# A change to a kernel

A Trainium2 kernel in raw Bass. Each change is traced through the code before it is run; then its result is given, and at the end why.

## The inputs

From the reference program:

~~~python
D_MODEL = 1024
BATCH = 1
SEQ = 128
DEPTH = 1
DEC_BATCH = 1
DEC_SEQ = 1024
PAST_LEN = 256
GRID_W = 64
GLA_HEADS = 4
GLA_DV = (D_MODEL // 2) // GLA_HEADS
GLA_DK = GLA_DV // 2
GLA_GATE_RANK = 16
GLA_GATE_NORM = 16.0
GLA_CHUNK = 64
HEAD_DIM = 64
ATT_HEADS = (D_MODEL // 2) // HEAD_DIM
KV_HEADS = ATT_HEADS // 4
Q_BLOCK = 128
ROPE_THETA = 10000.0
ROPE_AXIS_PAIRS = HEAD_DIM // 4
N_EXPERTS = 32
TOP_K = 4
EXPERT_FF = D_MODEL
SWIGLU_LIMIT = 7.0
SWIGLU_ALPHA = 1.702
RMS_EPS = 1e-6
SPLIT_SIZES = (GLA_HEADS * GLA_DK, GLA_HEADS * GLA_DK, GLA_HEADS * GLA_DV, GLA_HEADS * GLA_DV,
               GLA_GATE_RANK, GLA_GATE_RANK,
               ATT_HEADS * HEAD_DIM, KV_HEADS * HEAD_DIM, KV_HEADS * HEAD_DIM)
D_IN = sum(SPLIT_SIZES)
D_MIX = GLA_HEADS * GLA_DV + ATT_HEADS * HEAD_DIM
kernel_name = "hybrid_gla_gqa_moe_diffusion_step"
~~~

The reference program's inputs, by name, type and shape:

~~~text
x_prompt: float32 [1, 128, 1024]
x_sample: float32 [1, 1024, 1024]
c: float32 [1, 1024]
cache_k: float32 [1, 1, 256, 2, 64]
cache_v: float32 [1, 1, 256, 2, 64]
state_gla_fwd: float32 [1, 1, 4, 64, 128]
state_gla_bwd: float32 [1, 1, 4, 64, 128]
c_ctx: float32 [1024]
w_ada: float32 [1, 1024, 6144]
b_ada: float32 [1, 6144]
norm_mix: float32 [1, 1024]
w_in: float32 [1, 1024, 2336]
w_gate_f: float32 [1, 16, 256]
b_gate_f: float32 [1, 256]
w_gate_b: float32 [1, 16, 256]
b_gate_b: float32 [1, 256]
gla_norm: float32 [1, 128]
q_norm: float32 [1, 64]
k_norm: float32 [1, 64]
w_out: float32 [1, 1024, 1024]
norm_ffn: float32 [1, 1024]
w_router: float32 [1, 1024, 32]
b_router: float32 [1, 32]
w_gu: float32 [1, 32, 1024, 2048]
b_gu: float32 [1, 32, 2048]
w_down: float32 [1, 32, 1024, 1024]
b_down: float32 [1, 32, 1024]
final_norm: float32 [1024]
~~~

## The kernel

This version passes the check below. Parts that the changes do not touch are left out, as marked.

~~~python
import concourse.bass as bass
from concourse import mybir
from contextlib import ExitStack, contextmanager
P = 128
class Chain:
    def __init__(self, eng, sem):
        self.eng, self.sem, self.base, self.n = eng, sem, 0, 0
    def start(self, base=0):
        self.base, self.n = base, 0
    def link(self, ins):
        ins.then_inc(self.sem, 1)
        self.n += 1
        self.eng.wait_ge(self.sem, self.base + self.n)
def trunk_kernel(nc, t_in, t_out):
    F32, I32, U32 = mybir.dt.float32, mybir.dt.int32, mybir.dt.uint32
    ALU, ACT, AX = mybir.AluOpType, mybir.ActivationFunctionType, mybir.AxisListType
    ds = bass.ds
    DM = t_in["x_sample"].shape[2]
    KT = DM // P
# ... lines 20 to 24 left out
    NH, GH, DV = 8, 4, P
# ... lines 26 to 28 left out
    NE = t_in["w_router"].shape[2]
    TOPK = 4
    FF = t_in["w_down"].shape[2]
# ... lines 32 to 37 left out
    CHUNKS = 6
    RAW_SLOTS = 4
    HI_AHEAD, LO_AHEAD = 4, 3
    MAX_TILES = TOK * TOPK // P + NE
    hid = lambda name, shape, dt=F32: nc.dram_tensor(name, shape, dt, kind="Internal").ap()
    mod_d = hid("mod_rows", (2, 6, DM))
    x1_d = hid("x_after_mixing", (TOK, DM))
    h2_d = hid("expert_inputs", (TOK + PADS, DM))
    moe_d = hid("expert_sums", (TOK + PADS, DM))
    list_d = hid("expert_lists", (NE * LISTW, 2), I32)
# ... lines 48 to 56 left out
    with ctx:
# ... lines 58 to 61 left out
        def sem(name):
            if name not in sems:
                sems[name] = nc.alloc_semaphore(name=name)
            return sems[name]
# ... lines 66 to 77 left out
        def ar(at, n, rows=P, r0=0):
            assert at + n <= W
            return AR[r0:r0 + rows, at:at + n]
# ... lines 81 to 85 left out
        qaT = r3(ar(13824, 4 * TOK), 4)
        kaT = ar(18432, TOK + NC * P)
        va = r3(ar(19840, (NT + NC) * P), NT + NC)
        lrT = ar(21248, TOK, 2 * RANK)
        w_in = r3(ar(22400, KT * DIN), KT)
        xs = [ar(41088 + DM * i, DM) for i in range(2)]
        hT = [ar(43136 + DM * i, DM) for i in range(2)]
        mA = [ar(45184, DM), ar(46208, DM)]
        mAc = [ar(21248, DM), ar(44160, DM)]
        xjunk = ar(47232, H).bitcast(mybir.dt.bfloat16)
        sq = ar(47744, 640)
        qks = ar(48384, 512)
        sg = ar(48896, 512)
        qn = ar(49408, 640)
        qw = ar(50048, 640)
# ... lines 101 to 109 stand in the diff
            so[0] += n
            return small[0:rows, so[0] - n:so[0]]
        RING_A = [r3(ar(4608 + 4096 * i, 4096), KT) for i in range(3)]
        crow = ar(0, P, 2 * KT)
        scT = ar(52936, 2 * KT)
        sgc = ar(144, 2 * KT)
        brow = ar(512, 2048, 2)
        mrow = ar(2560, 2048, 2)
        nrow = ar(16896, DM, 2)
        D = ar(22400, 4 * TOK).rearrange("p (d q t) -> p d q t", d=2, q=2)
        RING_B = [r3(ar(27008 + 4096 * i, 4096), KT) for i in range(3)]
        ab = [ar(41088 + TOK * i, TOK) for i in range(2)]
        lg = [ar(43392 + TOK * i, TOK) for i in range(2)]
        pre = ar(45696, TOK)
# ... lines 124 to 131 left out
        S = r3(ar(36224, H), 4)
        St = r3(ar(36736, H), 4)
        seen = ar(37248, H).bitcast(I32)
# ... lines 135 to 141 left out
        on = ar(44672, H)
# ... lines 143 to 147 left out
        w_out = r3(ar(27008, KT * DM), KT)
        mE = [[ar(3 * DM * c + DM * i, DM) for i in range(3)] for c in range(2)]
        xr = ar(41472, DM)
        mixs = ar(42496, DM)
        x1 = ar(43520, DM)
        h2 = ar(44544, DM)
        mixT = ar(45568, DM)
        h2T = ar(46592, DM)
        junkE = ar(47616, H).bitcast(mybir.dt.bfloat16)
        w_rt = r3(ar(48128, KT * NE), KT)
        zeros = ar(49984, DM)
        spares = r3(ar(51072, TOPK * NE), TOPK)
        BF = mybir.dt.bfloat16
        raw = [ar(at, 4096) for at in (13824, 17920, 22016, 9728)]
        parts = [ar(26112 + 4096 * i, 4096).bitcast(BF) for i in range(CHUNKS)]
        w_hi, w_lo = [w[:, 0:4096] for w in parts], [w[:, 4096:8192] for w in parts]
        xg, xT, gw, uw, actT, yo = (ar(DM * i, DM) for i in range(6))
        act = uw
        xT_hi, xT_lo = xT.bitcast(BF)[:, 0:DM], xT.bitcast(BF)[:, DM:2 * DM]
# ... lines 167 to 172 stand in the diff
        fn = ar(6 * DM, DM)
        yf = [ar(7 * DM + DM * i, DM) for i in range(2)]
        WG = ar(51072, 2 * 2 * P, 2 * RANK).rearrange("p (d c) -> p d c", d=2)
        upper = ar(52680, P)
        ones = ar(52808, P)
        negh = sm(10)
        ss, msq, rstd = sm(1), sm(1), sm(1)
        ssq, vq, rq = sm(10), sm(10), sm(10)
        so4, vo4, ro4 = sm(4), sm(4), sm(4)
        vecs = sm(3 * 4 * NT).rearrange("p (k u g) -> p k u g", k=3, u=4)
        bgate = sm(4)
        mx, nmx, rs, rrs = sm(8), sm(8), sm(8), sm(8)
        top8, idxf, exg, gates = sm(8), sm(8), sm(4), sm(4)
        top8i = sm(8).bitcast(U32)
# ... lines 187 to 189 left out
        logit, brt, picked, pickedsum, place, expert, spare = (sm(NE) for _ in range(7))
        tokid = sm(NT)
        cnti, ntl, tstartf = sm(NE).bitcast(I32), sm(NE), sm(NE)
        tstart = sm(NE + 1).bitcast(I32)
        tlast = sm(NE).bitcast(I32)
        listed, held, current = sm(2).bitcast(I32), sm(2), sm(2)
# ... lines 196 to 200 left out
        def wait(eng, sem_, value):
            eng.wait_ge(sem_, value)
            if not isinstance(value, int):
                eng.wait_ge(sem("ident_in"), 16)
        def settle(eng, steps):
            eng.sem_inc(sem(steps), 1)
        with stage("const_set norms_in pads_out modc_in modl_in w_in_in x_in0 x_in1 rope_in1") as block:
            @block.sync
            def _(sp):
                sp.dma_start(crow[0:KT, :], t_in["c"][0].rearrange("(j p) -> j p", p=P)).then_inc(sem("cond_in"), 16)
                sp.dma_start(crow[KT:2 * KT, :], t_in["c_ctx"].rearrange("(j p) -> j p", p=P)).then_inc(sem("cond_in"), 16)
                sp.dma_start(ident, t_in["ident"]).then_inc(sem("ident_in"), 16)
# ... lines 213 to 226 left out
            def _(act):
# ... lines 228 to 234 left out
                act.dma_start(gn, spread(t_in["gla_norm"][0])).then_inc(sem("norms_in"), 16)
# ... lines 236 to 264 left out
            def _(pe):
                pe.wait_ge(sem("cond_in"), 32)
                pe.wait_ge(sem("ident_in"), 16)
                nc.tensor.transpose(bank(7, 2 * KT), crow, ident[0:2 * KT, 0:2 * KT]).then_inc(sem("condT_made"), 1)
# ... lines 269 to 275 left out
        with stage("const_set pads_out") as block:
            def tiles(eng, body):
                body(0, 0, 1, False)
                with eng.Fori(0, NS // 2) as i:
                    body(i * 2 + 1, 1, i + 1, True)
                    body(i * 2 + 2, 0, i + 2, True)
            @block.sync
            def _(sp):
                def load(g, slot, src_tile):
                    wait(sp, sem("x_transposed"), g - 1)
                    sp.dma_start(xs[slot], x_lat[ds(src_tile * P, P), :]).then_inc(sem(f"x_in{slot}"), 16)
                    wait(sp, sem("rotated"), g - 1)
                    sp.dma_start(rope[slot], t_in["rope"][ds(src_tile * P, P), :]).then_inc(sem(f"rope_in{slot}"), 16)
# ... lines 289 to 292 left out
                with sp.Fori(0, NS // 2 - 1) as i:
                    load(i * 2 + 2, 0, i * 2 + 1)
                    load(i * 2 + 3, 1, i * 2 + 2)
                load(NS, 0, NS - 1)
# ... lines 297 to 299 left out
            def _(act):
                act.wait_ge(sem("x_in0"), 16)
                nc.scalar.activation(xjunk, xs[0], ACT.Square, accum_out=ss).then_inc(sem("x_squared"), 1)
                def body(g, b, n, latent):
                    nb, nn = 1 - b, (n if b == 0 else n + 1)
                    wait(act, sem(f"x_in{nb}"), nn * 16)
                    wait(act, sem("x_normed"), g + 1)
                    nc.scalar.activation(xjunk, xs[nb], ACT.Square, accum_out=ss).then_inc(sem("x_squared"), 1)
                    wait(act, sem("proj_qb"), g + 1)
                    wait(act, sem("rotated"), g)
                    nc.scalar.activation(sq[:, 0:H], bank(2), ACT.Square).then_inc(sem("qb_squared"), 1)
                    wait(act, sem("proj_kv"), g + 1)
                    wait(act, sem("lr_transposed"), g)
                    nc.scalar.activation(lrs, bank(3, 32), ACT.Copy).then_inc(sem("lr_staged"), 1)
                    nc.scalar.activation(va[:, ds(g, 1), :], bank(3, P, 32 + P).unsqueeze(1), ACT.Copy).then_inc(sem("va_kept"), 1)
                    nc.scalar.activation(sq[:, H:H + P], bank(3, P, 32), ACT.Square).then_inc(sem("kb_squared"), 1)
                    wait(act, sem("x_transposed"), g + 2)
                    wait(act, sem("proj_ga"), g)
                    nc.scalar.activation(hT[nb], PS[:, 0:DM], ACT.Copy).then_inc(sem("hT_ready"), 1)
                    wait(act, sem("proj_qk"), g + 1)
                    wait(act, sem("qk_transposed"), g)
                    nc.scalar.activation(qks, bank(4), ACT.Copy).then_inc(sem("qk_staged"), 1)
                    wait(act, sem("qk_transposed"), g + 1)
                    nc.scalar.activation(qkT[:, :, ds(g * P, P)], r3(bank(7), 4), ACT.Copy).then_inc(sem("qkT_kept"), 1)
                    wait(act, sem("proj_ga"), g + 1)
                    wait(act, sem("ga_kept"), g)
                    nc.scalar.activation(sg, bank(6), ACT.Sigmoid).then_inc(sem("ga_sig"), 1)
                    wait(act, sem("lr_transposed"), g + 1)
                    nc.scalar.activation(kaT[:, ds(g * P, P)], bank(7, P), ACT.Copy)
                    nc.scalar.activation(lrT[:, ds(g * P, P)], PS[0:32, 7 * H + P:7 * H + 2 * P], ACT.Copy).then_inc(sem("lrT_kept"), 1)
                act.wait_ge(sem("x_transposed"), 1)
                nc.scalar.activation(hT[0], PS[:, 0:DM], ACT.Copy).then_inc(sem("hT_ready"), 1)
                tiles(act, body)
            @block.gpsimd
            def _(pool):
# ... lines 335 to 340 left out
                def body(g, b, n, latent):
                    norm_x(g + 2)
                    wait(pool, sem("qk_mean"), g + 1)
                    nc.gpsimd.tensor_tensor(rq, vq, negh, ALU.pow).then_inc(sem("qk_rstd"), 1)
                    wait(pool, sem("qk_scaled"), g + 1)
                    wait(pool, sem("rotated"), g)
                    for lo, m, half in ((0, NH, 0), (H, NKV, 1)):
                        nc.gpsimd.tensor_tensor(r3(qw[:, lo:lo + m * HD], m), r3(qn[:, lo:lo + m * HD], m),
                                                nw[:, half * HD:half * HD + HD].unsqueeze(1).broadcast_to([P, m, HD]),
                                                ALU.mult).then_inc(sem("qk_weighted"), 1)
                    if latent:
                        wait(pool, sem("qk_weighted"), g * 2 + 2)
                        wait(pool, sem(f"rope_in{b}"), (n if b else n - 1) * 16)
                        S2 = rope[b][:, HD:2 * HD]
                        pairs = lambda ap, o: ap.rearrange("p (h c two) -> p h c two", h=NH + NKV, two=2)[:, :, :, o]
                        for o in range(2):
                            nc.gpsimd.tensor_tensor(pairs(qn, o), pairs(qw, 1 - o),
                                                    S2.rearrange("p (c two) -> p c two", two=2)[:, :, o].unsqueeze(1)
                                                    .broadcast_to([P, NH + NKV, HD // 2]),
                                                    ALU.mult).then_inc(sem("swapped"), 1)
                    wait(pool, sem("ga_kept"), g + 1)
                    gg = ga_all[:, ds(g, 1), :].rearrange("p a (h c) -> p (a h) c", h=GH)
                    nc.gpsimd.tensor_tensor(gg, gg, gn.unsqueeze(1).broadcast_to([P, GH, DV]), ALU.mult).then_inc(sem("ga_done"), 1)
                tiles(pool, body)
            @block.vector
            def _(dve):
# ... lines 367 to 370 left out
                def norm_x(g, slot, nload, mods):
                    wait(dve, sem("x_squared"), g + 1)
                    nc.vector.tensor_scalar(msq, ss, 1.0 / DM, EPS, ALU.mult, ALU.add).then_inc(sem("x_mean"), 1)
# ... lines 374 to 379 left out
                def body(g, b, n, latent):
                    own.start(g * 3 if latent else 1)
                    norm_x(g + 1, 1 - b, None, mA)
                    wait(dve, sem("kb_squared"), g + 1)
                    own.link(nc.vector.tensor_reduce(ssq, r3(sq, NH + NKV), AX.X, ALU.add))
                    nc.vector.tensor_scalar(vq, ssq, 1.0 / HD, EPS, ALU.mult, ALU.add).then_inc(sem("qk_mean"), 1)
                    wait(dve, sem("qk_rstd"), g + 1)
                    nc.vector.tensor_tensor(r3(qn[:, 0:H], NH), r3(bank(2), NH), bc(rq[:, 0:NH], HD), ALU.mult).then_inc(sem("q_scaled"), 1)
                    nc.vector.tensor_tensor(r3(qn[:, H:H + P], NKV), r3(bank(3, P, 32), NKV), bc(rq[:, NH:NH + NKV], HD),
                                            ALU.mult).then_inc(sem("qk_scaled"), 1)
                    if latent:
                        C2 = rope[b][:, 0:HD]
                        wait(dve, sem("qk_weighted"), g * 2 + 2)
                        wait(dve, sem(f"rope_in{b}"), (n if b else n - 1) * 16)
                        own.link(nc.vector.tensor_tensor(r3(sq, NH + NKV), r3(qw, NH + NKV),
                                                         C2.unsqueeze(1).broadcast_to([P, NH + NKV, HD]), ALU.mult))
                        wait(dve, sem("swapped"), g * 2)
                        wait(dve, sem("lr_transposed"), g)
                        dve.wait_ge(sem("out_kv"), 32)
                        nc.vector.tensor_tensor(by_head(qr, "r v"), by_head(sq, "v r"), by_head(qn, "v r"), ALU.add)
                        nc.vector.tensor_tensor(qr[:, H:H + P], sq[:, H:H + P], qn[:, H:H + P], ALU.add).then_inc(sem("rotated"), 1)
                    else:
                        dve.wait_ge(sem("qk_weighted"), 2)
                        nc.vector.tensor_copy(by_head(qr, "r v"), by_head(qw, "v r"))
                        nc.vector.tensor_copy(qr[:, H:H + P], qw[:, H:H + P]).then_inc(sem("rotated"), 1)
                    wait(dve, sem("qa_transposed"), g + 1)
                    nc.vector.tensor_copy(qaT[:, :, ds(g * P, P)], r3(bank(7), 4)).then_inc(sem("qaT_kept"), 1)
                    wait(dve, sem("proj_va"), g + 1)
                    nc.vector.tensor_copy(v_all[:, ds(g, 1), :], bank(5).unsqueeze(1)).then_inc(sem("v_kept"), 1)
                    wait(dve, sem("ga_sig"), g + 1)
                    nc.vector.tensor_tensor(ga_all[:, ds(g, 1), :], bank(6).unsqueeze(1), sg.unsqueeze(1), ALU.mult).then_inc(sem("ga_kept"), 1)
                tiles(dve, body)
            @block.tensor
            def _(pe):
                def x_transpose(g, slot):
                    wait(pe, sem("x_normed"), g + 1)
                    wait(pe, sem("hT_ready"), g)
                    for j in range(KT):
                        last = nc.tensor.transpose(PS[:, j * P:(j + 1) * P], xs[slot][:, j * P:(j + 1) * P], ident)
# ... lines 419 to 427 left out
                def body(g, b, n, latent):
                    wait(pe, sem("hT_ready"), g + 1)
                    wait(pe, sem("qk_scaled"), g)
                    project(b, 2, 0, C_QB, H, "proj_qb")
                    project(b, 3, 0, C_LR, 32, None)
                    project(b, 3, 32, C_KB, 2 * P, "proj_kv")
                    x_transpose(g + 1, 1 - b)
                    wait(pe, sem("qk_staged"), g)
                    project(b, 4, 0, 0, H, "proj_qk")
                    wait(pe, sem("rotated"), g + 1)
                    wait(pe, sem("lrT_kept"), g)
                    for r in range(4):
                        last = nc.tensor.transpose(bank(7, P, r * P), qr[:, r * P:(r + 1) * P], ident)
                    last.then_inc(sem("qa_transposed"), 1)
                    wait(pe, sem("v_kept"), g)
                    project(b, 5, 0, 512, H, "proj_va")
                    wait(pe, sem("qk_staged"), g + 1)
                    wait(pe, sem("qaT_kept"), g + 1)
                    for r in range(4):
                        last = nc.tensor.transpose(bank(7, P, r * P), qks[:, r * P:(r + 1) * P], ident)
                    last.then_inc(sem("qk_transposed"), 1)
                    wait(pe, sem("ga_kept"), g)
                    project(b, 6, 0, 1024, H, "proj_ga")
                    wait(pe, sem("lr_staged"), g + 1)
                    wait(pe, sem("qkT_kept"), g + 1)
                    nc.tensor.transpose(bank(7, P), qr[:, H:H + P], ident)
                    nc.tensor.transpose(PS[0:32, 7 * H + P:7 * H + 2 * P], lrs, ident).then_inc(sem("lr_transposed"), 1)
                tiles(pe, body)
        NADA = 8
        with stage("pads_out state_in vecs_ready seen_in") as block:
            @block.sync
            def _(sp):
# ... lines 460 to 462 left out
                for d, name in enumerate(("b_gate_f", "b_gate_b")):
# ... lines 464 to 477 left out
                sp.dma_start(seen, t_in["seen"]).then_inc(sem("seen_in"), 16)
                for d, name in enumerate(("state_gla_fwd", "state_gla_bwd")):
# ... lines 480 to 483 left out
            def _(act):
                own = Chain(act, sem("own_b1_act"))
                act.wait_ge(sem("gate_b_in"), 64)
                for u in range(4):
# ... lines 488 to 492 left out
                    nc.scalar.activation(r3(a, 3), z, ACT.Abs, bias=bgate[:, u:u + 1]).then_inc(sem("abs_made"), 1)
                    act.wait_ge(sem("abs_made"), u + 1)
                    own.link(nc.scalar.activation(a, a, ACT.Exp, scale=-1.0))
                    nc.scalar.activation(a, a, ACT.Ln, bias=1.0).then_inc(sem("ln_made"), 1)
# ... lines 497 to 579 left out
        with stage("pads_out seen_in") as block:
# ... lines 581 to 586 left out
            def _(sp):
                sp.wait_ge(sem("added"), 1)
                for d, name in enumerate(("new_sf", "new_sb")):
# ... lines 590 to 594 left out
            def _(act):
# ... lines 596 to 602 left out
                with act.Fori(0, NT - 1) as g:
# ... lines 604 to 608 left out
            def _(pool):
# ... lines 610 to 613 left out
                with pool.Fori(0, NS) as i:
                    wait(pool, sem("stepped"), i)
                    for d, g in enumerate((i + 1, NS - i)):
# ... lines 617 to 624 left out
            def _(dve):
# ... lines 626 to 640 left out
                with dve.Fori(0, NT - 1) as g:
# ... lines 642 to 646 left out
                with dve.Fori(0, NS) as i:
                    own.start(i)
                    for d, g in enumerate((i + 1, NS - i)):
# ... lines 650 to 653 left out
                    for d, g in enumerate((i + 1, NS - i)):
# ... lines 655 to 660 left out
            def _(pe):
                def turn(g):
                    wait(pe, sem("kf_made"), g + 1)
                    wait(pe, sem("kTM_made"), g)
                    for u in range(4):
                        last = nc.tensor.transpose(bank(0, P, u * P), kf[:, u * P:(u + 1) * P], ident)
                    last.then_inc(sem("kf_transposed"), 1)
                def add(g):
                    wait(pe, sem("kTM_made"), g + 1)
                    wait(pe, sem("added"), g)
                    for u in range(4):
                        q = u % 2
                        last = nc.tensor.matmul(bank(1 + u // 2, 2 * P, q * 2 * P), kTM[:, u * P:(u + 1) * P],
                                                v_all[:, ds(g, 1), q * 2 * DV:(q + 1) * 2 * DV].rearrange("p o c -> p (o c)"),
# ... lines 675 to 677 left out
                with pe.Fori(0, NT - 1) as g:
# ... lines 679 to 681 left out
        with stage("pads_out") as block:
            @block.scalar
            def _(act):
# ... lines 685 to 695 left out
                with act.Fori(0, NT - 1) as g:
# ... lines 697 to 700 left out
            def _(pool):
                for half in range(2):
                    nc.gpsimd.memset(sc[half], 0.0).then_inc(sem("sc_cleared"), 1)
                with pool.Fori(0, NT) as g:
# ... lines 705 to 707 left out
            def _(dve):
# ... lines 709 to 723 left out
                def gated(g):
# ... lines 725 to 728 left out
                    nc.vector.tensor_scalar(vo4, so4, 1.0 / DV, EPS, ALU.mult, ALU.add).then_inc(sem("o_mean"), 1)
# ... lines 730 to 737 left out
                with dve.Fori(0, NT - 1) as g:
# ... lines 739 to 743 left out
            def _(pe):
# ... lines 745 to 753 left out
                def mix(g):
                    wait(pe, sem("gla_done"), g)
                    wait(pe, sem("gla_masked"), g * 2 + 2)
                    for q in range(2):
# ... lines 758 to 762 left out
                        for half in range(2):
                            h = 2 * q + half
                            for d in range(2):
                                u = 2 * d + q
                                last = nc.tensor.matmul(bank(2 + q, P, half * P), sc[half][:, u * P:(u + 1) * P],
                                                        v_all[:, ds(g, 1), h * DV:(h + 1) * DV].rearrange("p o c -> p (o c)"),
# ... lines 769 to 771 left out
                with pe.Fori(0, NT - 1) as g:
# ... lines 773 to 775 left out
        SCALE = float(HD) ** -0.5
# ... lines 777 to 779 left out
        with stage("pads_out mE_in w_out_in") as block:
            @block.sync
            def _(sp):
# ... lines 783 to 785 left out
                for c in range(2):
                    for i, r in enumerate((2, 4, 3)):
# ... lines 788 to 791 left out
            def _(pool):
# ... lines 793 to 798 left out
                with pool.Fori(2, NT) as g:
# ... lines 800 to 804 left out
            def _(act):
# ... lines 806 to 812 left out
                nc.scalar.activation(pr[0], PS[:, 0:KEYS], ACT.Exp, bias=nmx[:, 0:1], scale=SCALE,
                                     accum_out=rs[:, 0:1]).then_inc(sem("exp_made"), 1)
                with act.Fori(0, NS) as t:
                    for hh in range(NH):
# ... lines 817 to 821 left out
                        nc.scalar.activation(pr[nx % 2], PS[:, (nx % 2) * 3 * H:(nx % 2) * 3 * H + KEYS], ACT.Exp,
                                             bias=nmx[:, nx:nx + 1], scale=SCALE, accum_out=rs[:, nx:nx + 1]).then_inc(sem("exp_made"), 1)
            @block.vector
            def _(dve):
# ... lines 826 to 840 left out
                with dve.Fori(0, NS) as t:
# ... lines 842 to 858 left out
            def _(pe):
                pe.wait_ge(sem("cache_in"), 16 * 2 * NC)
                for a in range(NC):
                    last = nc.tensor.transpose(bank(7, P, a * P), kc[:, a, :], ident)
# ... lines 863 to 869 left out
                for hh in range(NH):
                    last = nc.tensor.transpose(PS[:, 2 * H + hh * P:2 * H + (hh + 1) * P], pr[0][:, hh * P:(hh + 1) * P], ident)
# ... lines 872 to 892 left out
                with pe.Fori(0, NS) as t:
                    for hh in range(NH):
# ... lines 895 to 897 left out
                        def turn(k0, k1):
                            for k in range(k0, k1):
                                last = nc.tensor.transpose(bank(6, P, (k - k0) * P), pr[hh % 2][:, k * P:(k + 1) * P], ident)
# ... lines 901 to 911 left out
                        for k in range(NS + NC):
                            if k == 8:
                                wait(pe, sem("pT_rest"), n * 2 + 2)
                            last = nc.tensor.matmul(bank(7, P, hh % RG * P), pT[hh % 2][:, k * P:(k + 1) * P], va[:, 1 + k, :], start=(k == 0), stop=(k == NS + NC - 1))
                        last.then_inc(sem("mixed"), 1)
        w_gu_v = t_in["w_gu"][0].rearrange("e (j p) n -> e p j n", p=P)
        w_dn_v = t_in["w_down"][0].rearrange("e (j p) n -> e p j n", p=P)
        def chunk_src(e, c):
            if c < 4:
                lo = (c % 2) * FF + (c // 2) * H
                return w_gu_v[ds(e, 1), :, :, lo:lo + H].rearrange("o p j n -> (o p) j n")
            j0 = (c - 4) * KT // 2
            return w_dn_v[ds(e, 1), :, j0:j0 + KT // 2, :].rearrange("o p j n -> (o p) j n")
        def rows_of(ap, c):
# ... lines 926 to 931 stand in the diff
            @block.sync
            def _(sp):
                sp.dma_start(w_rt, w_rt_v).then_inc(sem("w_rt_in"), 16)
                def tile(g, x_src):
                    wait(sp, sem("x1_made"), g)
                    sp.dma_start(xr, x_src).then_inc(sem("xr_in"), 16)
                    wait(sp, sem("x1_made"), g + 1)
                    sp.dma_start(x1_d[ds(g * P, P), :], x1).then_inc(sem("x1_out"), 16)
                    wait(sp, sem("h2_made"), g + 1)
                    sp.dma_start(h2_d[ds(g * P, P), :], h2).then_inc(sem("h2_out"), 16)
                tile(0, x_ctx)
                with sp.Fori(1, NT) as g:
                    tile(g, x_lat[ds(g * P - P, P), :])
                sp.wait_ge(sem("x1_out"), 16 * NT)
# ... lines 946 to 948 left out
            def _(act):
# ... lines 950 to 966 left out
                def gates_exp(b):
                    wait(act, sem("top_made"), b + 1)
                    nc.scalar.activation(exg, top8[:, 0:TOPK], ACT.Exp, bias=ntop, accum_out=gsum).then_inc(sem("gates_exp"), 1)
# ... lines 970 to 972 left out
                with act.Fori(1, NT) as g:
# ... lines 974 to 980 left out
            def _(pool):
# ... lines 982 to 990 left out
                def scatter(b):
                    wait(pool, sem("entries_made"), b + 1)
                    settle(pool, "pool_steps")
# ... lines 994 to 999 left out
                with pool.Fori(1, NT - 1) as g:
# ... lines 1001 to 1010 left out
            def _(dve):
                own = Chain(dve, sem("own_e"))
                FRONT_LINKS, BACK_LINKS = 1, 12
                def front(g, latent):
# ... lines 1015 to 1017 left out
                    nc.vector.tensor_tensor(x1, PS[:, 0:DM], gate, ALU.mult).then_inc(sem("mix_gated"), 1)
# ... lines 1019 to 1021 left out
                def norm(g, latent):
                    _, scale, shift = mE[0 if latent else 1]
                    wait(dve, sem("x1_squared"), g + 1)
                    nc.vector.tensor_scalar(msq, ss, 1.0 / DM, EPS, ALU.mult, ALU.add).then_inc(sem("x1_mean"), 1)
# ... lines 1026 to 1030 left out
                def pick(b):
                    wait(dve, sem("routed"), b + 1)
                    own.link(nc.vector.tensor_tensor(logit, bank(6, NE), brt, ALU.add))
                    settle(dve, "dve_steps")
                    own.link(nc.vector.max(out=top8, in_=logit))
                    settle(dve, "dve_steps")
# ... lines 1037 to 1045 left out
                def enter(b):
# ... lines 1047 to 1053 left out
                    own.link(nc.vector.scalar_tensor_tensor(place, expert, float(LISTW), bank(7, NE), ALU.mult, ALU.add))
# ... lines 1055 to 1063 left out
                with dve.Fori(1, NT) as g:
# ... lines 1065 to 1074 left out
                own.link(nc.vector.tensor_scalar(cnti, bank(6, NE), float(P - 1), None, ALU.add))
# ... lines 1076 to 1078 left out
                own.link(nc.vector.tensor_tensor_scan(tstartf, ones[:, 0:NE], ntl, 0.0, ALU.mult, ALU.add))
                nc.vector.tensor_copy(tstart[:, 1:NE + 1], tstartf).then_inc(sem("tiles_known"), 1)
                nc.vector.tensor_scalar(tlast, tstartf, -1.0, None, ALU.add).then_inc(sem("tiles_known"), 1)
            @block.tensor
            def _(pe):
# ... lines 1084 to 1086 left out
                def turn_mix(g):
                    wait(pe, sem("mix_staged"), g + 1)
                    wait(pe, sem("mixT_made"), g)
                    for j in range(KT):
                        last = nc.tensor.transpose(PS[:, 2 * H + j * P:2 * H + (j + 1) * P], mixs[:, j * P:(j + 1) * P], ident)
# ... lines 1092 to 1101 left out
                def turn_h2(b):
                    wait(pe, sem("h2_made"), b + 1)
                    wait(pe, sem("h2T_made"), b)
                    for j in range(KT):
                        last = nc.tensor.transpose(PS[:, 4 * H + j * P:4 * H + (j + 1) * P], h2[:, j * P:(j + 1) * P], ident)
                    last.then_inc(sem("h2_transposed"), 1)
                def route(b):
                    wait(pe, sem("h2T_made"), b + 1)
                    wait(pe, sem("top_made"), b)
                    for j in range(KT):
                        last = nc.tensor.matmul(bank(6, NE), h2T[:, j * P:(j + 1) * P], w_rt[:, j, :], start=(j == 0), stop=(j == KT - 1))
                    last.then_inc(sem("routed"), 1)
                def rank(b):
                    wait(pe, sem("picked_made"), b + 1)
                    wait(pe, sem("entries_made"), b)
                    nc.tensor.matmul(bank(7, NE), upper, picked, start=True, stop=False)
                    nc.tensor.matmul(bank(7, NE), ones, pickedsum, start=False, stop=True).then_inc(sem("placed"), 1)
# ... lines 1119 to 1122 left out
                with pe.Fori(1, NT) as g:
# ... lines 1124 to 1133 left out
                nc.tensor.matmul(bank(6, NE), ones, pickedsum, start=True, stop=True).then_inc(sem("counted"), 1)
        def bound(eng, e):
            return eng.value_load(tstart[0:1, ds(e, 1)], min_val=0, max_val=MAX_TILES)
        def expert_tiles(eng, body):
            with eng.Fori(0, NE) as e:
                s, n = bound(eng, e), bound(eng, e + 1)
                with eng.Fori(s, n) as j:
                    body(e, j, s)
        def expert_tiles_dividing(eng, body):
            def between(e, s1, last):
                with eng.If_lt(eng.to_reg(s1), last):
                    with eng.Fori(s1, last) as j:
                        body(e, j, False, None)
            with eng.Fori(0, NE - 1) as e:
                s = bound(eng, e)
                last = eng.value_load(tlast[0:1, ds(e, 1)], min_val=0, max_val=MAX_TILES)
                with eng.If_lt(eng.to_reg(s), last):
                    body(e, s, True, None)
                    between(e, s + 1, last)
                    body(e, last, False, last + 1)
                with eng.If_lt(eng.to_reg(last), s + 1):
                    body(e, s, True, s + 1)
            s, n = bound(eng, NE - 1), bound(eng, NE)
            body(NE - 1, s, True, None)
            between(NE - 1, s + 1, n)
        with stage("") as block:
            @block.sync
            def _(sp):
                def load(e, c):
                    if c in (0, 3):
                        wait(sp, sem(f"lo_made{c}"), e)
                    elif c in (1, 2):
                        wait(sp, sem(f"lo_made{c + 3}"), e)
# ... lines 1167 to 1198 stand in the diff
                nc.gpsimd.memset(held, 0.0).then_inc(sem("first_set"), 1)
                pool.wait_ge(sem("first_set"), 1)
                nc.gpsimd.tensor_scalar(held.bitcast(I32)[:, 0:1], tokid[:, NT - 1:NT], float(P), None, ALU.add).then_inc(sem("held_made"), 1)
                def add_up(j):
                    wait(pool, sem("added_up"), j * 16)
                    wait(pool, sem("held_made"), j + 1)
                    settle(pool, "pool_steps")
                    nc.gpsimd.tensor_copy(current, held).then_inc(sem("taken"), 1)
                    def send():
                        wait(pool, sem("taken"), j + 1)
                        wait(pool, sem("y_made"), j + 1)
                        settle(pool, "pool_steps")
                        pool.indirect_dma_start(out=moe_d, out_offset=bass.IndirectOffsetOnAxis(ap=current.bitcast(U32)[:, 0:1], axis=0),
                                                in_=yo, in_offset=None, compute_op=ALU.add).then_inc(sem("added_up"), 16)
                    return send
                def gather(j):
                    wait(pool, sem("x_turned"), j * 2)
# ... lines 1216 to 1222 stand in the diff
                                             skip_runtime_bounds_check_because="an expert has at most TOK rows, in TOK / 128 tiles")
                    pool.dma_start(listed, list_d[ds(row, P), :]).then_inc(sem("listed_in"), 16)
                    wait(pool, sem("listed_in"), j * 16 + 16)
                    gather(j)
                    send = add_up(j)
# ... lines 1228 to 1236 stand in the diff
                wait(pool, sem("gathered"), T * 16 + 16)
            @block.scalar
            def _(act):
                def hi(e, c, n):
                    if n is not None:
                        wait(act, sem(f"used{c}"), n)
                    loads = 16 * (e + 1) if c in (0, 3) else 32 * e + 16 * (c // RAW_SLOTS + 1)
                    wait(act, sem(f"w_in{slot_of(c)}"), loads)
                    nc.scalar.activation(w_hi[c], raw[slot_of(c)], ACT.Copy).then_inc(sem(f"hi_made{c}"), 1)
                def turned_x(j, half):
                    wait(act, sem("x_turned"), j * 2 + half + 1)
                    nc.scalar.activation(xT_hi[:, half * H:(half + 1) * H], bank(7), ACT.Copy).then_inc(sem("xhi_made"), 1)
                def turned_act(j, half):
                    wait(act, sem("act_turned"), j * 2 + half + 1)
# ... lines 1251 to 1259 left out
                def body(e, j, first, n):
# ... lines 1261 to 1263 left out
                    def at_first(c):
                        if first:
                            hi(e, c, j)
                    sigmoid(j, 0)
                    if first:
# ... lines 1269 to 1273 left out
                    if first:
# ... lines 1275 to 1279 left out
                    if first:
                        at_last(0)
                    turned_x(j + 1, 1)
                    if first:
# ... lines 1284 to 1286 left out
                    wait(act, sem("y_biased"), j + 1)
                    wait(act, sem("taken"), j + 2)
                    nc.scalar.activation(yo, yo, ACT.Copy, scale=current[:, 1:2]).then_inc(sem("y_made"), 1)
                    if first:
                        at_last(2)
                    at_last(3)
                expert_tiles_dividing(act, body)
            @block.vector
            def _(dve):
                own = Chain(dve, sem("own_f"))
                LINKS = 6
                def lo(e, c, pieces=(0, 1)):
                    n = w_lo[c].shape[1] // 2
                    cols = slice(pieces[0] * n, (pieces[-1] + 1) * n)
                    wait(dve, sem(f"hi_made{c}"), e + 1)
                    ins = nc.vector.tensor_tensor(w_lo[c][:, cols], raw[slot_of(c)][:, cols], w_hi[c][:, cols], ALU.subtract)
                    if pieces[-1] == 1:
                        ins.then_inc(sem(f"lo_made{c}"), 1)
                def x_lo(j, half):
                    cols = slice(half * H, (half + 1) * H)
                    wait(dve, sem("xhi_made"), j * 2 + half + 1)
                    nc.vector.tensor_tensor(xT_lo[:, cols], bank(7), xT_hi[:, cols], ALU.subtract).then_inc(sem("xlo_made"), 1)
                def act_lo(j, half):
                    cols = slice(half * H, (half + 1) * H)
                    wait(dve, sem("ahi_made"), j * 2 + half + 1)
                    nc.vector.tensor_tensor(aT_lo[:, cols], bank(6), aT_hi[:, cols], ALU.subtract).then_inc(sem("alo_made"), 1)
# ... lines 1313 to 1319 stand in the diff
                def up(j, half):
                    cols = slice(half * H, (half + 1) * H)
                    g_, u_ = gw[:, cols], uw[:, cols]
                    wait(dve, sem(f"used{2 * half + 1}"), j + 1)
                    nc.vector.tensor_tensor(u_, bank(2 * half + 1), bias[:, FF + half * H:FF + (half + 1) * H], ALU.add).then_inc(sem("gu_biased"), 1)
                    wait(dve, sem("gu_biased"), j * 2 + half + 1)
                    own.link(nc.vector.tensor_scalar(u_, u_, 7.0, -7.0, ALU.min, ALU.max))
                    own.link(nc.vector.scalar_tensor_tensor(u_, u_, 1.0, g_, ALU.add, ALU.mult))
                    wait(dve, sem("sig_made"), j * 2 + half + 1)
                    nc.vector.tensor_tensor(act[:, cols], u_, sgm, ALU.mult).then_inc(sem("act_made"), 1)
                x_lo(0, 0)
                x_lo(0, 1)
                for c in range(LO_AHEAD):
                    lo(0, c)
                def body(e, j, first, n):
# ... lines 1335 to 1337 left out
                    def at_first(c, pieces=(0, 1)):
                        if first:
                            lo(e, c, pieces)
                    own.start(j * LINKS)
                    gate(e, j, 0)
                    at_first(3)
                    up(j, 0)
                    at_first(4)
                    if not first:
                        at_last(0)
                    gate(e, j, 1)
                    act_lo(j, 0)
                    at_first(5, (0,))
                    up(j, 1)
                    x_lo(j + 1, 0)
                    act_lo(j, 1)
                    at_first(5, (1,))
                    if first:
# ... lines 1356 to 1362 stand in the diff
                    at_last(2)
                    assert own.n == LINKS
                expert_tiles_dividing(dve, body)
            @block.tensor
            def _(pe):
                def turn_x(j, half):
                    if half == 0:
                        wait(pe, sem("gathered"), j * 16 + 16)
                    wait(pe, sem("xlo_made"), j * 2 + half)
                    for k in range(4):
                        c = half * 4 + k
                        last = nc.tensor.transpose(bank(7, P, k * P), xg[:, c * P:(c + 1) * P], ident)
                    last.then_inc(sem("x_turned"), 1)
                def turn_act(j, half):
                    wait(pe, sem("act_made"), j * 2 + half + 1)
                    wait(pe, sem("alo_made"), j * 2 + half)
                    for k in range(4):
                        c = half * 4 + k
                        last = nc.tensor.transpose(bank(6, P, k * P), act[:, c * P:(c + 1) * P], ident)
                    last.then_inc(sem("act_turned"), 1)
                def product(to, parts, k, c, kk, cols, first, final):
                    hi_, lo_ = (x[:, k * P:(k + 1) * P] for x in parts)
                    wh, wl = rows_of(w_hi[c], c)[:, kk, cols], rows_of(w_lo[c], c)[:, kk, cols]
                    nc.tensor.matmul(to, hi_, wh, start=first, stop=False)
# ... lines 1387 to 1390 left out
                def body(e, j, s):
                    wait(pe, sem("xlo_made"), j * 2 + 2)
                    for c in range(4):
                        wait(pe, sem(f"lo_made{c}"), e + 1)
                        if c in (0, 2):
                            wait(pe, sem("gu_biased"), j * 2)
                        for k in range(KT):
                            last = product(bank(c), (xT_hi, xT_lo), k, c, k, slice(0, H), k == 0, k == KT - 1)
                        last.then_inc(sem(f"used{c}"), 1)
                        if c == 2:
                            turn_act(j, 0)
                    turn_x(j + 1, 0)
                    wait(pe, sem("y_biased"), j)
                    for half in range(2):
                        wait(pe, sem(f"lo_made{4 + half}"), e + 1)
                        wait(pe, sem("alo_made"), j * 2 + half + 1)
                        for a in range(2):
                            for k in range(4):
                                last = product(bank(4 + a), (aT_hi, aT_lo), half * 4 + k, 4 + half, k, slice(a * H, (a + 1) * H),
                                               half == 0 and k == 0, half == 1 and k == 3)
                            if half == 0 and a == 0:
                                turn_act(j, 1)
                        last.then_inc(sem(f"used{4 + half}"), 1)
                        if half == 0:
                            turn_x(j + 1, 1)
                expert_tiles(pe, body)
        with stage("") as block:
            @block.sync
            def _(sp):
# ... lines 1420 to 1422 left out
                def load(g, slot):
                    wait(sp, sem("final_made"), g - 1)
                    sp.dma_start(ys[slot], moe_d[ds(g * P, P), :]).then_inc(sem(f"ys_in{slot}"), 16)
                    sp.dma_start(xf[slot], x1_d[ds(g * P, P), :]).then_inc(sem(f"ys_in{slot}"), 16)
# ... lines 1427 to 1429 left out
                with sp.Fori(0, NS // 2 - 1) as i:
                    load(i * 2 + 2, 0)
                    load(i * 2 + 3, 1)
                load(NT - 1, 0)
            @block.scalar
            def _(act):
                def body(g, slot, n):
                    wait(act, sem("final_summed"), g + 1)
                    nc.scalar.activation(ys[slot], xf[slot], ACT.Square, accum_out=ss).then_inc(sem("final_squared"), 1)
                    wait(act, sem("final_made"), g + 1)
                    to = t_out["y_prompt"][0] if n is None else t_out["y_sample"][0, ds(g * P - P, P), :]
                    act.dma_start(to, yf[slot]).then_inc(sem(f"y_out{slot}"), 16)
                body(0, 0, None)
                with act.Fori(0, NS // 2) as i:
                    body(i * 2 + 1, 1, 0)
                    body(i * 2 + 2, 0, 0)
# ... lines 1446 to 1448 left out
            def _(pool):
                with pool.Fori(0, NT) as g:
# ... lines 1451 to 1453 left out
            def _(dve):
                own = Chain(dve, sem("own_g"))
                dve.wait_ge(sem("mG_in"), 48)
                def body(g, slot, n, cond):
                    own.start(g)
                    wait(dve, sem(f"ys_in{slot}"), n * 32)
                    own.link(nc.vector.tensor_tensor(ys[slot], ys[slot], mG[cond], ALU.mult))
                    nc.vector.tensor_tensor(xf[slot], xf[slot], ys[slot], ALU.add).then_inc(sem("final_summed"), 1)
                    wait(dve, sem("final_squared"), g + 1)
                    nc.vector.tensor_scalar(msq, ss, 1.0 / DM, EPS, ALU.mult, ALU.add).then_inc(sem("final_mean"), 1)
                    wait(dve, sem("final_rstd"), g + 1)
                    wait(dve, sem(f"y_out{slot}"), n * 16 - 16)
                    nc.vector.scalar_tensor_tensor(yf[slot], xf[slot], rstd, fn, ALU.mult, ALU.mult).then_inc(sem("final_made"), 1)
                body(0, 0, 1, 1)
                with dve.Fori(0, NS // 2) as i:
                    body(i * 2 + 1, 1, i + 1, 0)
                    body(i * 2 + 2, 0, i + 2, 0)
def constants(NS, NT, NE, LISTW, HD, grid_w=64, theta=10000.0):
    import numpy as np
    out = {"ident": np.eye(P, dtype=np.float32)}
# ... lines 1474 to 1479 left out
    out["expert_id"] = np.arange(NE, dtype=np.float32)
    pads = np.zeros((NE * LISTW, 2), np.int32)
    pads[:, 0] = NT * P + np.arange(NE * LISTW) % P
# ... lines 1483 to 1489 left out
_INS = ["x_prompt", "x_sample", "c", "cache_k", "cache_v", "state_gla_fwd", "state_gla_bwd", "c_ctx", "w_ada", "b_ada",
        "norm_mix", "w_in", "w_gate_f", "b_gate_f", "w_gate_b", "b_gate_b", "gla_norm", "q_norm", "k_norm", "w_out",
        "norm_ffn", "w_router", "b_router", "w_gu", "b_gu", "w_down", "b_down", "final_norm"]
_OUTS = [("y_prompt", (1, 128, 1024)), ("y_sample", (1, 1024, 1024)), ("new_k", (1, 1, 128, 2, 64)),
         ("new_v", (1, 1, 128, 2, 64)), ("new_sf", (1, 1, 4, 64, 128)), ("new_sb", (1, 1, 4, 64, 128))]
def kernel(**inputs):
# ... lines 1496 to 1501 left out
    t_in, t_out, given = {}, {}, {}
    for n, a in arrays.items():
        given[f"in_{n}"] = a
        t_in[n] = nc.dram_tensor(f"in_{n}", a.shape, mybir.dt.from_np(a.dtype), kind="ExternalInput").ap()
# ... lines 1506 to 1510 left out
~~~

## The check

Each version is built for the chip and then run in the instruction-level simulator with its race detector on. The run must end, and the outputs must be finite and agree with the reference within bounds. A version can fail by a data race, a semaphore race, a deadlock, NaN or inf, wrong values, a read of memory that it has not written, or a refusal by the build. The simulator fills memory that was never written with NaN and refuses most reads of bytes that still belong to an earlier tile.

## Change 1, to the kernel above

~~~diff
--- before.py
+++ after.py
@@ -101,9 +101,9 @@
         qr = ar(50688, 640)
         lrs = ar(51328, 32)
         rope = [ar(51360 + 128 * i, 128) for i in range(2)]
-        ident = ar(51616, P)
+        ident = ar(51872, P)
         nw = ar(51744, 2 * HD)
-        gn = ar(51872, DV)
+        gn = ar(51616, DV)
         small = ar(52000, 680)
         so = [0]
         def sm(n, rows=P):
@@ -167,6 +167,7 @@
         aT_hi, aT_lo = actT.bitcast(BF)[:, 0:DM], actT.bitcast(BF)[:, DM:2 * DM]
         sgm = ar(6 * DM, H)
         bias = ar(6 * DM + H, 3 * DM)
+        BIAS_ROWS = 50688
         ys = [ar(DM * i, DM) for i in range(2)]
         xf = [ar(2 * DM + DM * i, DM) for i in range(2)]
         mG = [ar(4 * DM, DM), ar(5 * DM, DM)]
@@ -926,6 +927,8 @@
             return r3(ap, KT if c < 4 else KT // 2)
         def slot_of(c):
             return c if c < RAW_SLOTS else c - 3
+        def bias_row(i):
+            return ar(BIAS_ROWS, DM, 1, 32 * i)
         def raw_chunk(c):
             return rows_of(raw[slot_of(c)], c)
         with stage("w_in0 w_in1 w_in2") as block:
@@ -1167,32 +1170,26 @@
                     else:
                         wait(sp, sem(f"lo_made{c - 3}"), e + 1)
                     sp.dma_start(raw_chunk(c), chunk_src(e, c)).then_inc(sem(f"w_in{slot_of(c)}"), 16)
-                def gate_up_bias(e):
-                    sp.dma_start(bias[:, 0:2 * FF], t_in["b_gu"][0, ds(e, 1), :].rearrange("o n -> (o n)").partition_broadcast(P)).then_inc(sem("b_gu_in"), 16)
-                def down_bias(e):
-                    sp.dma_start(bias[:, 2 * FF:2 * FF + DM], t_in["b_down"][0, ds(e, 1), :].rearrange("o n -> (o n)").partition_broadcast(P)).then_inc(sem("b_dn_in"), 16)
-                gate_up_bias(0)
+                def bias_rows(e):
+                    wait(sp, sem("bias_spread"), e * 3)
+                    for i, src in enumerate((t_in["b_gu"][0, ds(e, 1), 0:FF], t_in["b_gu"][0, ds(e, 1), FF:2 * FF], t_in["b_down"][0, ds(e, 1), :])):
+                        sp.dma_start(bias_row(i), src).then_inc(sem("bias_in"), 16)
+                bias_rows(0)
                 load(0, 3)
                 load(0, 4)
                 load(0, 5)
-                down_bias(0)
                 load(1, 0)
                 load(1, 1)
-                def chunks_of(e, s, ahead):
+                def chunks_of(e):
                     load(e, 2)
-                    load(e, 3)
-                    wait(sp, sem("gu_biased"), s * 2)
-                    gate_up_bias(e)
-                    load(e, 4)
-                    load(e, 5)
-                    if ahead:
-                        load(e + 1, 0)
-                        load(e + 1, 1)
-                    wait(sp, sem("y_biased"), s)
-                    down_bias(e)
+                    bias_rows(e)
+                    for c in range(3, CHUNKS):
+                        load(e, c)
                 with sp.Fori(1, NE - 1) as e:
-                    chunks_of(e, bound(sp, e), True)
-                chunks_of(NE - 1, bound(sp, NE - 1), False)
+                    chunks_of(e)
+                    load(e + 1, 0)
+                    load(e + 1, 1)
+                chunks_of(NE - 1)
             @block.gpsimd
             def _(pool):
                 nc.gpsimd.memset(yo, 0.0).then_inc(sem("y_made"), 1)
@@ -1216,7 +1213,13 @@
                     settle(pool, "pool_steps")
                     pool.indirect_dma_start(out=xg, out_offset=None, in_=h2_d,
                                             in_offset=bass.IndirectOffsetOnAxis(ap=listed.bitcast(U32)[:, 0:1], axis=0)).then_inc(sem("gathered"), 16)
-                def body(e, j, s):
+                def spread_bias(e, i):
+                    wait(pool, sem("bias_spread"), e * 3 + i)
+                    wait(pool, sem("bias_in"), e * 48 + 48)
+                    settle(pool, "pool_steps")
+                    nc.gpsimd.partition_broadcast(bias[:, i * DM:(i + 1) * DM], bias_row(i)).then_inc(sem("bias_spread"), 1)
+                def body(e, j, s, first):
+                    wait(pool, sem("bias_spread"), e * 3 if first else e * 3 + 3)
                     wait(pool, sem("held_made"), j + 1)
                     wait(pool, sem("gathered"), j * 16)
                     row = nc.s_assert_within(e * LISTW + (j - s) * P, 0, (NE - 1) * LISTW + TOK - P,
@@ -1228,9 +1231,28 @@
                     wait(pool, sem("taken"), j + 1)
                     settle(pool, "pool_steps")
                     nc.gpsimd.tensor_copy(held, listed.bitcast(F32)).then_inc(sem("held_made"), 1)
+                    if first:
+                        wait(pool, sem("held_made"), j + 2)
+                        wait(pool, sem("gu_biased"), s * 2)
+                        spread_bias(e, 0)
+                        spread_bias(e, 1)
                     send()
-                expert_tiles(pool, body)
+                    if first:
+                        wait(pool, sem("y_biased"), s)
+                        spread_bias(e, 2)
+                pool.wait_ge(sem("held_made"), 1)
+                for i in range(3):
+                    spread_bias(0, i)
+                with pool.Fori(0, bound(pool, 1)) as j:
+                    body(0, j, 0, False)
+                with pool.Fori(1, NE) as e:
+                    s, n = bound(pool, e), bound(pool, e + 1)
+                    body(e, s, s, True)
+                    with pool.If_lt(pool.to_reg(s + 1), n):
+                        with pool.Fori(s + 1, n) as j:
+                            body(e, j, s, False)
                 T = pool.value_load(tstart[0:1, NE:NE + 1], min_val=0, max_val=MAX_TILES)
+                pool.wait_ge(sem("bias_spread"), NE * 3)
                 gather(T)
                 add_up(T)()
                 wait(pool, sem("added_up"), T * 16 + 16)
@@ -1313,7 +1335,7 @@
                 def gate(e, j, half):
                     g_ = gw[:, half * H:(half + 1) * H]
                     if half == 0:
-                        wait(dve, sem("b_gu_in"), e * 16 + 16)
+                        wait(dve, sem("bias_spread"), e * 3 + 2)
                     wait(dve, sem(f"used{2 * half}"), j + 1)
                     own.link(nc.vector.tensor_tensor(g_, bank(2 * half), bias[:, half * H:(half + 1) * H], ALU.add))
                     nc.vector.tensor_scalar(g_, g_, 7.0, None, ALU.min).then_inc(sem("g_made"), 1)
@@ -1356,7 +1378,7 @@
                         at_last(0)
                     x_lo(j + 1, 1)
                     at_last(1)
-                    wait(dve, sem("b_dn_in"), e * 16 + 16)
+                    wait(dve, sem("bias_spread"), e * 3 + 3)
                     wait(dve, sem("used5"), j + 1)
                     wait(dve, sem("added_up"), j * 16 + 16)
                     nc.vector.tensor_tensor(yo, PS[:, 4 * H:6 * H], bias[:, 2 * FF:2 * FF + DM], ALU.add).then_inc(sem("y_biased"), 1)
~~~

### Trace

1. The diff, hunk by hunk.
- Hunk 1: `ident` moves to column 51872 and `gn` to 51616. Both are 128 wide.
- Hunk 2: new constant `BIAS_ROWS = 50688`.
- Hunk 3: `bias_row(i)` is one partition, 32·i, columns 50688 to 51711.
- Hunk 4 (sync): the broadcast bias DMAs go, with `b_gu_in`, `b_dn_in` and the waits on `gu_biased` and `y_biased`. `bias_rows(e)` issues three row DMAs on `bias_in`, after a wait on `bias_spread`.
- Hunk 5 (pool): `spread_bias` does a `partition_broadcast` into `bias[:, i*DM:(i+1)*DM]`. `body` gains `first` and a leading wait on `bias_spread`.
- Hunk 6 (pool): spreads inside first tiles, three spreads before the loop, new loops, and a final wait for `NE * 3`.
- Hunks 7 and 8 (vector): the bias waits move to `bias_spread` at `e*3+2` and `e*3+3`.

2. The swap. `ident` spans 51872 to 51999 and ends where `small` begins at 52000. `gn` spans 51616 to 51743 and ends where `nw` begins. Both are filled under their names by the unchanged DMAs on `ident_in` and `norms_in`. `WG` spans 51072 to 51583 and `spares` 51072 to 51199, so neither reaches either place. No new neighbour overlaps them.

3. What do the bias rows overlay? Among the printed buffers, columns 50688 to 51711 on partitions 0, 32 and 64 cover `qr`, `lrs`, `rope`, `WG`, `spares`, part of `zeros` (49984 to 51007) and the first 96 columns of `gn`.
- `parts[5]` spans 46592 to 50687 and ends just below the rows.
- `ident`, which the expert stage still reads, now starts at 51872, above 51711.
- The printed uses of `gn`, `qr`, `lrs` and `rope` lie in earlier stages.
- The readers of `zeros` and `spares` are left out, as is the body of `stage`. The expert stage opens with `stage("")`.

No printed line of the expert stage reads these bytes under another name.

4. `bias` spans 6656 to 9727, and `raw[3]` starts at 9728. The three slices are gate, up and down, matching `b_gu[..., 0:FF]`, `b_gu[..., FF:2*FF]` and `b_down`. With FF = DM = 1024, `gate` reads `half*H`, `up` reads `FF + half*H`, and the down add reads `2*FF`. The sources are [1, 1024], as are the rows. The layout agrees with the readers.

5. Legality. `partition_broadcast` has both operands in SBUF, and its sources start at partitions 0, 32 and 64. Whether GpSimd accepts this instruction beside the others in the stage, and with these start partitions, the Trainium skill does not say. This stays an open build risk.

6. Can a wait on `bias_in` be met by the wrong DMAs? The Trainium skill, "DMA: Bandwidth & Descriptors", warns that DMAs in flight on one semaphore can fill each other's count. The pool waits for `e*48+48`, the full total of expert e's three DMAs. Sync issues expert e+1's DMAs only after `wait(sp, sem("bias_spread"), e * 3)` taken at e+1, which needs 3e+3. For e=0 the values are 48 and then 3. For e=31 the pool waits for 1536. The later increments follow the pool's wait, so only expert e's DMAs can meet it. The same line keeps sync from overwriting rows that a broadcast still reads.

7. Counting `bias_spread`. Each spread waits for `e*3+i` and then adds one. Expert 0 gives 1, 2, 3 before the loop, expert 1 gives 4, 5, 6, and expert 31 gives 94, 95, 96 = `NE*3`. Each increment is issued only after the previous one has landed, so every value has one producer. The vector wait for 3e+2 means gate and up are both written, and 3e+3 means down is written. `up(j, 0)` follows `gate(e, j, 0)` on the same engine, behind that wait.

8. Overwriting `bias` while VectorE reads expert e-1's values.
- Rows 0 and 1: `wait(pool, sem("gu_biased"), s * 2)`. The increment 2s comes from `up(s-1, 1)`, the last reader of the up slice. `gate(s-1, 1)` read the gate slice earlier and passed `own.link`, so that read had completed. `up(s-1, 0)` is followed by a wait on its own increment.
- Row 2: `wait(pool, sem("y_biased"), s)`, raised by tile s-1's down add, the last reader.

Both overwrites are covered.

9. Neighbours on GpSimd. The Trainium skill, "GPSIMD Engine Reference", warns that consecutive Pool instructions are no barrier between cores.
- Before the first spread: `pool.wait_ge(sem("held_made"), 1)` covers the `tensor_scalar`.
- In a first body: the `held` copy brings `held_made` to j+2, since one increment precedes the loop, and `wait(pool, sem("held_made"), j + 2)` covers it.
- After spread 1, `send` touches only `current`, `yo` and `moe_d`, none of them in `bias` or the rows.
- The next body starts with a wait for 3e+3. If that body is the first tile of e+1, its wait `3(e+1)` is the same number.

10. Deadlock at the start? The pool's first spreads need `bias_in` 48, and `bias_rows(0)` is sync's first act, with a wait for 0. The pool then enters `body(0, 0, 0, False)` with `bias_spread` at 3. The prologue lines of the other engines are partly left out. Nothing printed makes sync wait on them before `bias_rows(0)`.

11. Deadlock in steady state? The pool runs a tile ahead: TensorE's `turn_x(j + 1, 0)` inside tile j needs `gathered` from pool body j+1. Take one tile per expert, e=1, s=1.
- Pool `body(1,1,1,True)` gathers tile 1 first and then waits for `gu_biased` 2. That comes from tile 0, whose products c=0..3 need chunks 0 to 3 of expert 0, `bias_spread` 2 and `xlo_made` 2.
- Spread(1,0) needs `bias_in` 96. Sync gets there after `load(0,5)`, `load(1,0)`, `load(1,1)` and `load(1,2)`. `load(1,1)` waits for `lo_made4` 1 and `load(1,2)` for `lo_made5` 1.
- In VectorE's tile 0, `at_first(4)` precedes `up(0,1)`. `at_first(5, (1,))` follows `x_lo(1, 0)` and `act_lo(0, 1)`. These need `turn_x(1,0)`, whose gather is already issued, and `turn_act(0,1)`, which needs `lo_made4` and `y_biased` 0. None depends on spread(1,0) or on this body's `send`.
- So `lo_made5` arrives, the rows load, and the spreads run.

12. The rest of that trip. `send` at j=1 waits for `y_made` 2: the memset's increment plus tile 0's scale. That scale needs `y_biased` 1 and `taken` 2. `add_up(1)` gave `taken` 2 before the spreads. `y_biased` 1 needs `bias_spread` 3, `used5` 1 and `added_up` 16, the last from body 0's `send`. Spread(1,2) then waits for `y_biased` 1, already met. VectorE's tile 1 needs 5 and then 6, both now given. Sync's `bias_rows(2)` needs 6, and spread(1,2) needs nothing later from sync than `bias_rows(1)`. With several tiles per expert, `lo_made5` comes in the expert's first tile, which is earlier still. For e=31, `chunks_of(31)` waits for 93, the pool reaches 96, and `gather(T)` follows. No cycle forms.

13. Empty experts. The pool now runs `body(e, s, s, True)` unconditionally, which needs at least one tile per expert. `expert_tiles_dividing` also runs one body per expert on ScalarE and VectorE in every branch, while TensorE runs `Fori(s, n)`. These counts agree in the passing kernel when n > s for these inputs, and the pool now follows the same count. The lines that form `ntl` are left out.

14. Removed waits. Sync's `gu_biased` and `y_biased` waits guarded only `bias`, and they reappear on the pool (step 8). The order of the loads and their `lo_made` waits are unchanged, so the `w_in` counts that `hi` waits for still hold.

15. Weighing. No race, wrong count or cycle follows from the printed lines. The riskiest new access is the broadcast into `bias` over the previous expert's values, closed by `wait(pool, sem("gu_biased"), s * 2)` and `wait(pool, sem("y_biased"), s)`. What stays open is the build's acceptance of `partition_broadcast` and the unseen readers of the overlaid bytes. The forecast is a pass.

Verdict before the run: it passes the check (chance of passing: 66 in 100).

### Result

The version failed with a data race.

~~~text
RaceCondition: Serialization hazard (Pool instruction with Q7 core 2 reading SBUF partitions 32-47 then Pool instruction with Q7 core 0 reading SBUF partitions 32-47): the earlier instruction completes at semaphore $123 >= 48 and engine Pool has only waited for $123 >= 32 when the current instruction issues; two Q7 cores both reading, or both writing, the same 16 SBUF partitions at the same time can corrupt data and hang the Pool engine (seen on trn2 hardware). Make the Pool engine wait for the earlier instruction's completion before it issues the current one.
Earlier instruction:
I-3868 :  PL DMACopy out=[dt.float32@arena_set:[[53200, 128], [1, 1024]]] in=[dt.float32@expert_inputs_set:[[1024, 1280], [1, 1024]], dt.uint32@arena_set+52644:[[53200, 128], [1, 1]], R[Pool_last_index_3866]] queue=qPoolDynamic mode=Copy oob_is_err=True cce_op=AluOpType.bypass single_packet=False ant_dge_precooked=False  update:S[gathered]+=16
Current instruction:
I-3902 :  PL PartitionBroadcast out=[dt.float32@arena_set+7680:[[53200, 128], [1, 1024]]] in=[dt.float32@arena_set+1753088:[[53200, 1], [1, 1024]]] isa_opcode=240 verify=True op_name=PartitionBroadcast _channels=128  update:S[bias_spread]++1
~~~

## Trying a fix

The earlier instruction is `gather(2)`, complete at `gathered` 48; Pool has waited only for `j * 16` = 32. The current one is `spread_bias(e, 1)`: its output starts at 6656 + 1024 = 7680, its source at 32 · 53200 + 50688 = 1753088, partition 32. Q7 cores count from the operand's start, so core 0 reads that row while core 2 may still read the gather's indices in `listed` there. Change 1's broadcast after `gather(j)` set this off; `held_made` does not cover the gather. The same slip stands twice around `send()`: `spread_bias(e, 1)` before it, and `spread_bias(e, 2)` at partition 64 after it. A repair needs a wait for the gather, all three spreads before `send()`, and a wait for the last. Step 9 missed these pairs.

~~~diff
--- before.py
+++ after.py
@@ -1234,11 +1234,12 @@
                     if first:
                         wait(pool, sem("held_made"), j + 2)
+                        wait(pool, sem("gathered"), j * 16 + 16)
                         wait(pool, sem("gu_biased"), s * 2)
                         spread_bias(e, 0)
                         spread_bias(e, 1)
-                    send()
-                    if first:
                         wait(pool, sem("y_biased"), s)
                         spread_bias(e, 2)
+                        wait(pool, sem("bias_spread"), e * 3 + 3)
+                    send()
                 pool.wait_ge(sem("held_made"), 1)
                 for i in range(3):
~~~

At j = 2 Pool waits for `gathered` 48 before any spread, and for `bias_spread` `e * 3 + 3` before `send()` reads `current`. The next body already waits for `added_up`. Moving the `y_biased` wait before `send()` should close no cycle: `send()` waits for `y_made` s + 1, which needs `y_biased` s anyway, and that add needs only the previous body's send. Counts stay unchanged. A further fault hidden behind this early stop is the remaining risk, and a pass is likely. Chance of passing: 84 in 100.

The patched version passed the check.

The run confirms that the check finds no fault once the gather and the third spread are waited for; the patched version was not run on a chip. The patch cures the fault by real ordering, and no run tested the move of `send()` alone. It gives up the overlap of the gather, and of the scatter, with the spreads. "All three spreads before `send()`" is not needed: waits for `bias_spread` before it and `added_up` before spread 2 would also order them. The add does not need "only the previous body's send": `wait(dve, sem("used5"), j + 1)` stands before it too.

## Why change 1 failed

The rule comes from the message: two Q7 cores may not both read, or both write, the same 16 SBUF partitions at once, even at different bytes. The cores are counted from the start partition of the operand, so a row on partition 32 or 64 is read by core 0, while an index over all 128 partitions is read there by core 2 or 4.

Before the change no broadcast from such a row stood beside the gather or the scatter, so each core kept to its own partitions.

The message says this can corrupt data and hang the Pool engine, as seen on trn2.

The trace in hindsight. Step 9 went wrong. Its list of GpSimd neighbours covered the `held` copy and `send`, but never visited `gather(j)`, issued earlier in the same body. Step 11 saw the order ("gathers tile 1 first and then waits for `gu_biased` 2") but tested it only for deadlock. In step 11's one-tile case `bias_in` 96 still comes behind tile 1's gather, through `turn_x(1, 0)` and `lo_made5`. With several tiles in the expert before, `lo_made5` comes in its first tile, as step 12 says, and nothing printed holds spreads 0 and 1 behind tile j's gather.

Step 9 also cleared `send` with "none of them in `bias` or the rows", assuming that only shared bytes conflict. The checker compares 16-partition groups, and `current` spans partitions 32 and 64 too. Step 5 treated the start partitions as a build risk only. Step 15's claim that no race follows from the printed lines falls with step 9: it weighed only the broadcast's writes into `bias`, while the race lies in the read of its row.

The build risk that step 5 left open did not come true: the patched version, with the same broadcasts, passed. The counts in steps 7, 11 and 12 hold on recount.

To carry over. When a Pool instruction has an operand that starts at a partition other than 0, as a `partition_broadcast` from partition 32 does, list every Pool instruction that may still be in flight around it, before and after, indirect DMAs and their index operands included. Work out which core takes which partitions, comparing groups of 16 partitions rather than bytes. Where two different cores would both read, or both write, one group, check that the earlier instruction's full completion is ordered before the later one issues, by a direct wait, through a chain of waits, or by an explicit drain.
